# A change to a kernel

A Trainium2 kernel in raw Bass. Each change is traced through the code before it is run; then its result is given, and at the end why.

## The inputs

From the reference program:

~~~python
D_MODEL = 2048
BATCH = 1
SEQ = 256
DEPTH = 2
N_MIXERS = 4
HEAD_DIM = 128
GROUP_WIDTH = D_MODEL // N_MIXERS
MIX_WIDTH = N_MIXERS * GROUP_WIDTH
N_HEADS = GROUP_WIDTH // HEAD_DIM
Q_BLOCK = 128
ROPE_THETA = 10000.0
RMS_EPS = 1e-6
NEG_INF = -1e30
CMP_LEN = 32
CMP_STRIDE = 16
CMP_HIDDEN = HEAD_DIM
SEL_LEN = 64
SEL_TOPN = 16
WINDOW = 512
FORCED_BONUS = 1e6
MLA_Q_RANK = 384
MLA_KV_RANK = 128
MLA_NOPE = 128
MLA_ROPE = 64
MLA_V = 128
IN_WIDTH = sum(width for _, width in IN_SPLITS)
DEPTH_2 = 1
HEAD_DIM_2 = 64
A_HEADS = 8
A_WIDTH = A_HEADS * HEAD_DIM_2
DILATED_PAIRS = ((128, 1), (512, 4), (2048, 16))
B_WIDTH = 512
CONV_WIDTH = 31
C_Q_HEADS = 16
C_KV_HEADS = 2
C_WIDTH = C_Q_HEADS * HEAD_DIM_2
C_WINDOW = 128
MIX_WIDTH_2 = A_WIDTH + B_WIDTH + C_WIDTH
IN_WIDTHS = (A_WIDTH, A_WIDTH, A_WIDTH,
             B_WIDTH, B_WIDTH,
             C_WIDTH, C_KV_HEADS * HEAD_DIM_2, C_KV_HEADS * HEAD_DIM_2)
IN_WIDTH_2 = sum(IN_WIDTHS)
BLOCK = 128
EPS = 1e-6
def setup_inputs(seed=0):
    out = dict(first_inputs(seed))
    for name, value in second_inputs(seed + 1).items():
        if name != "x":
            out[name + "_2"] = value
    return out
def setup_inputs(seed=0):
    import zlib
    import numpy as np
    out = dict(_drawn_inputs(seed))
    spreads = {}
    factors = {'nsa_cmp_pos_k': 22.356,
     'nsa_cmp_pos_v': 6.719,
     'mla_q_norm_g': 8.0,
     'mla_kv_norm_g': 7.518,
     'norm1_g_2': 8.0,
     'a_q_g_2': 8.0,
     'a_k_g_2': 8.0,
     'conv_b_2': 25.149,
     'conv_ln_g_2': 45.393,
     'conv_ln_b_2': 43.131,
     'c_q_g_2': 8.0,
     'c_k_g_2': 8.0,
     'c_sinks_2': 149.316,
     'norm2_g_2': 6.082}
    for name, (base, spread) in spreads.items():
        noise = np.random.default_rng([zlib.crc32(name.encode()), seed]).standard_normal(out[name].shape)
        drawn = base * np.exp(spread * noise) if base else spread * noise
        out[name] = jnp.asarray(drawn.astype(out[name].dtype))
    for name, factor in factors.items():
        out[name] = (out[name] * factor).astype(out[name].dtype)
    return out
~~~

## The kernel

This version passes the check below. Parts that the changes do not touch are left out, as marked.

~~~python
from contextlib import ExitStack
import numpy as np
import concourse.bass as bass
from concourse import mybir
P = 128
F32 = mybir.dt.float32
F32R = mybir.dt.float32r
BF16 = mybir.dt.bfloat16
ALU = mybir.AluOpType
ACT = mybir.ActivationFunctionType
AX = mybir.AxisListType.X
LAYERS = 2
DM = 2048
T = 256
TB = T // P
# ... lines 16 to 19 left out
HD = 128
# ... lines 21 to 28 left out
GN = 512
RAW_SLOTS = 4
SPLIT_SLOTS = 4
# ... lines 32 to 36 left out
N_SMALL = sum(w for _, w in SMALL_COLUMNS)
GROUPS = (
# ... lines 39 to 67 left out
        self.weight, self.pieces, self.kts, self.layout = weight, pieces, kts, layout
        self.pair, self.operand, self.ktiles, self.first, self.last = pair, operand, ktiles, first, last
        self.n = sum(w for _, w in pieces)
        self.after_mid = None
        self.after = None
        self.by_rows = False
def slots_of(units):
    return [units[i:i + SLOT_UNITS] for i in range(0, len(units), SLOT_UNITS)]
def input_units(weight, groups):
    def unit(name, pieces, g, layout, j):
        source, pieces = ("w_small", ((0, N_SMALL),)) if name == "nsa_win_small" else (weight, pieces)
        return Unit(source, pieces, (2 * j, 2 * j + 1), layout, g % 2, "x", KT, j == 0, j == KT // 2 - 1)
    return [unit(name, pieces, g, layout, j) for g, (name, pieces, layout) in enumerate(groups)
            for j in range(KT // 2)]
def output_unit(weight, g, pair, last_pair, first_pair=0):
    return Unit(weight, ((g * GN, GN),), (2 * pair, 2 * pair + 1), "t", g % 2, "mix", KT,
                pair == first_pair, pair == last_pair)
def with_compress_units(slots):
    units = [Unit("cmp_w1", ((0, 4 * HD),), (2 * j, 2 * j + 1), "cmp", None, "cmp",
                  CMP_STRIDE, j == 0, j == CMP_STRIDE // 2 - 1) for j in range(CMP_STRIDE // 2)]
    for first, slot in zip((0, SLOT_UNITS), CMP_SLOTS):
        slots[slot] = [u for pair in zip(slots[slot], units[first:first + SLOT_UNITS]) for u in pair]
    return slots
def output_slots():
    units = [output_unit("w_out", g, pair, 7) for g in range(DM // GN) for pair in range(8)]
    units[6].after_mid = NG * 2
    units[-1].by_rows = True
    return slots_of(units)
# ... lines 96 to 100 left out
    slots = [early(0, 4, 5), early(1, 4, 5), early(0, 6, 7) + early(1, 6), early(1, 7), early(2, 4, 5, 6),
             early(2, 7), early(3, 4), early(3, 5, 6, 7) + late(0, 0, 1), late(0, 2, 3) + late(1, 0, 1),
             late(1, 2, 3), late(2, 0, 1, 2, 3), late(3, 0, 1), late(3, 2, 3)]
    slots[7][3].after_mid = 22
    slots[8][0].after = "conv_rows2"
    slots[8][2].after_mid = 23
# ... lines 107 to 109 left out
LAYER_SLOTS = with_compress_units(slots_of(input_units("w_in", GROUPS))) + output_slots()
WIN_SLOTS = NG * 2
NSLOT = len(LAYER_SLOTS)
LAYER_UNITS = sum(len(s) for s in LAYER_SLOTS)
SLOTS_2 = slots_of(input_units("w_in_2", GROUPS_2)) + output_slots_2()
WIN_SLOTS_2 = len(GROUPS_2) * 2
NSLOT_2 = len(SLOTS_2)
UNITS_2 = sum(len(s) for s in SLOTS_2)
CONV_UNIT = sum(len(s) for s in SLOTS_2[:WIN_SLOTS_2 + 8]) + 1
FFN_STEPS = DFF // GN
# ... lines 120 to 125 stand in the diff
    def page(size, *names):
        nonlocal off
        for n in names:
            at[n] = off
# ... lines 130 to 142 left out
    page(16 * kb, "raw")
    page(16 * kb, "wh")
    page(16 * kb, "wl")
# ... lines 146 to 222 left out
def build(nc, d, out):
    with ExitStack() as ctx:
# ... lines 225 to 228 left out
        def sem(name):
            return ctx.enter_context(nc.semaphore(name))
        raw = sb("raw", [P, RAW_SLOTS, 2, GN])
        wh = sb("wh", [P, SPLIT_SLOTS, 2, GN], F32R)
        wl = sb("wl", [P, SPLIT_SLOTS, 2, GN], F32R)
# ... lines 234 to 321 left out
        ah, al = sb("ah", [P, FFN_KT, T], F32R), sb("al", [P, FFN_KT, T], F32R)
        xn3 = sb("xn3", [P, DM])
        silu, act_a = sb("silu", [P, TB, 512]), sb("act", [P, TB, 512])
        psum = ctx.enter_context(nc.psum_tensor("psum", [P, 8, 512], F32))
        acc = [psum[:, 0:2, :], psum[:, 2:4, :]]
        accf = [a.rearrange("p b c -> p (b c)") for a in acc]
        st = psum[:, 4:8, :].rearrange("p b c -> p (b c)")
        all_banks = psum[:, :, :].rearrange("p b c -> p (b c)")
        raw_loaded = [sem(f"raw_loaded{i}") for i in range(RAW_SLOTS)]
        hi_done = sem("hi_done")
        lo_done = sem("lo_done")
        unit_used = sem("unit_used")
        stage_done = sem("stage_done")
        act_mid_done = sem("act_mid_done")
        dve_mid_done = sem("dve_mid_done")
        named = {}
        def s(name):
            if name not in named:
                named[name] = sem(name)
# ... lines 341 to 346 stand in the diff
        layer_loads = sem("layer_loads")
        w2_loaded = sem("w2_loaded")
        bias_loaded = sem("bias_loaded")
        post_g_loaded = sem("post_g_loaded")
        block2_loads = sem("block2_loads")
        out_stored = sem("out_stored")
        norm_g_loaded = sem("norm_g_loaded")
        ffn_high = sem("ffn_high")
        CONSTS = [(ident_b[:, :], "c_ident_b"), (tri_up[:, :], "c_tri_up"), (neg_tri[:, :], "c_neg_tri"),
                  (causal_b[:, :], "c_causal_b"), (strict_t_b[:, :], "c_strict_t_b"),
                  (keep_t_b[:, :], "c_keep_t_b"), (cos_t[:, :, :], "c_cos"), (sin_t[:, :, :, :], "c_sin"),
                  (cos_m[:, :, :], "c_cos_m"), (sin_m[:, :, :, :], "c_sin_m"), (row_ok, "c_row_ok"),
                  (cmp_mask_b[:, :], "c_cmp_mask_b"), (cos_c[0:NCMP, :], "c_cos_c"),
# ... lines 360 to 364 left out
        BIAS_GROUPS = [g for g, (_, _, layout) in enumerate(GROUPS) if layout == "t"]
        BIAS_DMAS = [len(GROUPS[g][1]) for g in BIAS_GROUPS]
        BIAS_TOTAL = sum(BIAS_DMAS)
        def rows(weight, l):
            if weight in ("w_in", "w_out", "w_small", "cmp_w1"):
                return d[weight][bass.ds(l, 1), :, :].rearrange("a k n -> (a k) n")
            return d[weight][0, :, :]
        def weight_src(unit, l, c0, w):
            m = rows(unit.weight, l)
            v = m.rearrange("(t p) n -> p t n", p=P)
            return v[:, unit.kts[0]:unit.kts[-1] + 1, c0:c0 + w]
        operands = {"x": (xh, xl), "mix": (mh, ml), "mix2": (mh2, ml2), "act": (ah, al)}
        class Place:
            def __init__(self, units, slots, loads, once, single):
                self.units, self.slots, self.loads, self.once, self.single = units, slots, loads, once, single
        loads_before = [[0] * RAW_SLOTS]
        n_units = 0
        for slot in LAYER_SLOTS:
            for unit in slot:
                row = list(loads_before[-1])
                row[n_units % RAW_SLOTS] += len(unit.pieces)
# ... lines 386 to 390 left out
        def after(units, slots):
            return Place(LAYERS * LAYER_UNITS + units, LAYERS * NSLOT + slots,
                         [LAYERS * q + units // RAW_SLOTS for q in LAYER_PIECES], 1, True)
        def pieces_loaded(place, n):
            within = n // RAW_SLOTS + 1 if place.single else loads_before[n + 1][n % RAW_SLOTS]
            return 16 * (place.loads[n % RAW_SLOTS] + within)
        wait_passed = {name: sem(f"{name}_wait_passed") for name in ("sp", "pe", "act", "dve", "pool")}
        def stand_alone(eng, name):
            eng.sem_inc(wait_passed[name], 1)
        def load_unit(sp, place, n, unit, src):
            sp.wait_ge(lo_done, place.units + n + 1)
            stand_alone(sp, "sp")
            off = 0
            for piece, (c0, w) in enumerate(unit.pieces):
                sp.dma_start(raw[:, n % RAW_SLOTS, 0:len(unit.kts), off:off + w], src(unit, c0, w))\
                    .then_inc(raw_loaded[n % RAW_SLOTS], 16)
                off += w
        def split_high(place, n, unit):
            act = nc.scalar
            act.wait_ge(raw_loaded[n % RAW_SLOTS], pieces_loaded(place, n))
            act.wait_ge(unit_used, place.units + n + 1)
            k = len(unit.kts)
            act.activation(wh[:, n % SPLIT_SLOTS, 0:k, 0:unit.n], raw[:, n % RAW_SLOTS, 0:k, 0:unit.n],
                           ACT.Copy).then_inc(hi_done, 1)
        def split_low(place, n, unit):
            dve = nc.vector
            dve.wait_ge(hi_done, place.units + n + 1)
            k = len(unit.kts)
# ... lines 419 to 432 stand in the diff
                    o, lhsT = psum[0:2 * CMP_ROWS, 7, :], cmpT[:, b, 0:2 * CMP_ROWS]
                    pe.matmul(o, lhsT, wh[:, slot, kk, :], start=unit.first and kk == 0, stop=False)
                    ins = pe.matmul(o, lhsT, wl[:, slot, kk, :], start=False, stop=unit.last and kk == 1)
                ins.then_inc(unit_used, 1)
                return
            ah_, al_ = operands[operand or unit.operand]
            out_ = acc[unit.pair]
            if unit.by_rows:
                for tb in range(TB):
                    tok = slice(tb * P, (tb + 1) * P)
                    for kk, kt in enumerate(unit.kts):
                        o, hi_w, lo_w = out_[:, tb, 0:unit.n], wh[:, slot, kk, 0:unit.n], wl[:, slot, kk, 0:unit.n]
                        pe.matmul(o, ah_[:, kt, tok], hi_w, start=False, stop=False)
                        pe.matmul(o, ah_[:, kt, tok], lo_w, start=False, stop=False)
                        ins = pe.matmul(o, al_[:, kt, tok], hi_w, start=False, stop=kk == len(unit.kts) - 1)
# ... lines 448 to 453 stand in the diff
                if unit.layout == "t":
                    for tb in range(TB):
                        tok = slice(tb * P, (tb + 1) * P)
                        o = out_[:, tb, 0:unit.n]
                        pe.matmul(o, ah_[:, kt, tok], hi_w, start=first, stop=False)
                        pe.matmul(o, ah_[:, kt, tok], lo_w, start=False, stop=False)
                        ins = pe.matmul(o, al_[:, kt, tok], hi_w, start=False, stop=last)
                else:
                    for j in range(H):
                        o = accf[unit.pair][:, j * T:(j + 1) * T]
                        f = slice(j * P, (j + 1) * P)
                        pe.matmul(o, hi_w[:, f], ah_[:, kt, :], start=first and j % 2 == 0, stop=False,
                                  skip_group_check=True)
                        pe.matmul(o, lo_w[:, f], ah_[:, kt, :], start=False, stop=False, skip_group_check=True)
                        ins = pe.matmul(o, hi_w[:, f], al_[:, kt, :], start=False, stop=last,
                                        skip_group_check=True)
            ins.then_inc(unit_used, 1)
        def pe_stage(place, h, stage):
            pe = nc.tensor
            pe.wait_ge(act_mid_done, place.slots + h + 1)
            pe.wait_ge(dve_mid_done, place.slots + h + 1)
            stand_alone(pe, "pe")
            if stage is nothing:
# ... lines 477 to 479 left out
        def act_mid(place, h, units, mid):
            act = nc.scalar
            act.wait_ge(unit_used, SPLIT_SLOTS + place.units + units)
# ... lines 483 to 486 left out
        def dve_mid(place, h, units, mid):
            dve = nc.vector
            dve.wait_ge(unit_used, SPLIT_SLOTS + place.units + units)
            dve.wait_ge(stage_done, place.slots + h + 2)
            stand_alone(dve, "dve")
            mid()
            dve.drain().then_inc(dve_mid_done, 1)
        def nothing():
            pass
        def score_places():
            for h in range(4):
                yield h, 1, st[:, h * 256:(h + 1) * 256], 256, h % 2 == 0
# ... lines 499 to 577 left out
        def dve_rope(src, dst, tmp, cos, sin, m, half, parts=P):
# ... lines 579 to 604 left out
        def pool_rstd(count, name, parts, sums=sq_sums, rstd=rstd):
# ... lines 606 to 608 left out
            for part, width in parts:
                pool.tensor_scalar(out=sums[:, part], in0=sums[:, part], scalar1=1.0 / width, scalar2=EPS,
                                   op0=ALU.mult, op1=ALU.add).then_inc(s(name + "_ms"), 1)
            pool.wait_ge(s(name + "_ms"), count * len(parts))
            stand_alone(pool, "pool")
            lo_, hi_ = min(part.start for part, _ in parts), max(part.stop for part, _ in parts)
            pool.tensor_tensor(out=rstd[:, lo_:hi_], in0=sums[:, lo_:hi_],
                               in1=minus_half.to_broadcast([P, hi_ - lo_]), op=ALU.pow).then_inc(s(name + "_rstd"), 1)
        def pool_norm(place, name):
            pool_rstd(TB * (place.once - 1) + 1, name, [(slice(0, 1), DM)], x_sums, x_rstd)
            pool_rstd(TB * place.once, name, [(slice(1, TB), DM)], x_sums, x_rstd)
        def conv_taps(a, b):
            for j in range(a, b):
                for ct in range(4):
                    src, w = conv_h[:, ct, j:j + T], conv_wT[:, ct, j:j + 1]
                    if j == 0:
                        nc.vector.tensor_scalar(out=conv_y[:, ct, :], in0=src, scalar1=w, scalar2=conv_b[:, ct:ct + 1],
                                                op0=ALU.mult, op1=ALU.add)
                    else:
                        nc.vector.scalar_tensor_tensor(out=conv_y[:, ct, :], in0=src, scalar=w, in1=conv_y[:, ct, :],
                                                       op0=ALU.mult, op1=ALU.add)
                nc.vector.drain()
        def wait_x(eng, name, updates, b):
            if name == "pre" and updates == 0:
                eng.wait_ge(x_loaded[b], 16)
            else:
                eng.wait_ge(x_ready, BLOCKS * (updates - 1) + b + 1)
        def act_norm(name, scratch, updates, tb):
            act = nc.scalar
            for b in range(BLOCKS if updates <= LAYERS else 1):
                wait_x(act, name, updates, b)
            act.activation(scratch[:, :], x[:, tb, :], ACT.Square, accum_out=x_sums[:, tb:tb + 1])
            act.drain().then_inc(s(name + "_sums"), 1)
        def turn_x(kts, dst, col0):
            for kt in kts:
                for tb in range(TB):
                    c = col0 + (kt - kts[0]) * T + tb * P
                    ins = nc.tensor.transpose(dst[:, c:c + P], x[:, tb, kt * P:(kt + 1) * P], ident[:, :])
                if kt % 2:
                    yield ins
        EARLY_KT = 12
# ... lines 650 to 663 stand in the diff
            return nc.vector.scalar_tensor_tensor(out=xl[:, kt, :], in0=src, scalar=norm_g[:, kt:kt + 1],
                                                  in1=xh[:, kt, :].bitcast(F32), op0=ALU.mult, op1=ALU.subtract)
        def act_operand(place, name, part):
            nc.scalar.wait_ge(s(name + "_turned"), PARTS * (place.once - 1) + part + 1)
            for kt in (2 * part, 2 * part + 1):
                ins = x_high(kt, all_banks[:, x_column(kt):x_column(kt) + T])
            ins.then_inc(s(name + "_high"), 1)
        def dve_operand(place, name, part):
            nc.vector.wait_ge(s(name + "_high"), PARTS * (place.once - 1) + part + 1)
            for kt in (2 * part, 2 * part + 1):
                ins = x_low(kt, all_banks[:, x_column(kt):x_column(kt) + T])
            ins.then_inc(s(name + "_operand"), 1)
        EARLY_UNITS = 3
        def act_first(place, name, updates, scratch, units):
            nc.scalar.wait_ge(norm_g_loaded, 16 * (updates + 1))
            if updates:
# ... lines 680 to 688 stand in the diff
                ahead = n + 1 if updates else n
                if ahead < PARTS:
                    split_high(place, ahead, units[ahead])
                act_operand(place, name, n)
        def dve_first(place, name, updates, units, update, last_group):
            nc.vector.wait_ge(norm_g_loaded, 16 * (updates + 1))
            def operand(n):
                dve_operand(place, name, n)
# ... lines 697 to 705 stand in the diff
                return
            update(0)
            operand(0)
            operand(1)
            update(1)
            split(3)
            last_group()
            operand(2)
            operand(3)
            update(2)
            split(4)
            split(5)
            operand(4)
            operand(5)
            update(3)
            split(6)
            operand(6)
            split(7)
            operand(7)
        def pe_idle_products(n, wide=True):
            for _ in range(n):
                if wide:
                    nc.tensor.matmul(acc[0][:, 0, 0:384].rearrange("p (a c) -> p a c", a=3), ident_b[:, :],
                                     over(causal_b[:, :], 3), start=True, stop=True, skip_group_check=True)
                else:
                    nc.tensor.matmul(acc[0][:, 0, 0:P], ident[:, :], ident[:, :], start=True, stop=True,
                                     skip_group_check=True)
# ... lines 733 to 744 stand in the diff
                for tb in range(TB):
                    ins = pe.transpose(st[:, bank * 512 + j * T + tb * P:bank * 512 + j * T + (tb + 1) * P],
                                       o[:, tb, j * P:(j + 1) * P], ident[:, :])
            return ins
        def act_mix_high(place, name, hi, kt0, bank):
            nc.scalar.activation(hi[:, kt0:kt0 + 4, :].rearrange("p k t -> p (k t)"),
                                 st[:, bank * 512:bank * 512 + 1024], ACT.Copy).then_inc(s(name + "_mix_high"), 1)
        def dve_mix_low(place, name, hi, lo, kt0, bank):
            nc.vector.wait_ge(s(name + "_mix_high"), place.once)
            nc.vector.tensor_tensor(out=lo[:, kt0:kt0 + 4, :].rearrange("p k t -> p (k t)"),
                                    in0=st[:, bank * 512:bank * 512 + 1024],
                                    in1=hi[:, kt0:kt0 + 4, :].rearrange("p k t -> p (k t)").bitcast(F32),
                                    op=ALU.subtract)
        FFN_UNITS, FFN_SLOTS = 16, 3
        FFN_SLOT_ENDS = (4, 8, 16)
        def ffn_place(i):
            a = after(UNITS_2, NSLOT_2)
            return Place(a.units + i * FFN_UNITS, a.slots + i * FFN_SLOTS,
                         [q + i * (FFN_UNITS // RAW_SLOTS) for q in a.loads], 1, True)
        def down_place(i):
            a = after(UNITS_2 + FFN_STEPS * FFN_UNITS, NSLOT_2 + FFN_STEPS * FFN_SLOTS + 1)
            return Place(a.units + i * 2 * DOWN_UNITS, a.slots + i * 2,
                         [q + i * (2 * DOWN_UNITS // RAW_SLOTS) for q in a.loads], 1, True)
        def gate_up_units():
            return [Unit(w, ((0, GN),), (2 * j, 2 * j + 1), "t", i, "x", KT, j == 0, j == KT // 2 - 1)
                    for i, w in enumerate(("w_gate_2", "w_up_2")) for j in range(KT // 2)]
        def down_units(g):
            return [Unit("w_down_2", ((0, GN),), kts, "t", g, "act", FFN_KT, j == 0, j == 23)
                    for j, kts in enumerate(DOWN_KTS)]
        block = ctx.enter_context(nc.Block())
        @block.sync
        def _(sp):
# ... lines 777 to 793 stand in the diff
                        n += 1
            place, n = after(0, 0), 0
            for slot in SLOTS_2:
                for unit in slot:
                    load_unit(sp, place, n, unit, layer_src(0))
                    n += 1
            with sp.Fori(0, FFN_STEPS) as i:
                place = ffn_place(i)
                for n, unit in enumerate(gate_up_units()):
                    load_unit(sp, place, n, unit, lambda unit, c0, w: rows(unit.weight, 0).rearrange(
                        "(t p) n -> p t n", p=P)[:, unit.kts[0]:unit.kts[-1] + 1, bass.ds(i * GN, GN)])
            with sp.Fori(0, 2) as i:
                place = down_place(i)
                for g in range(2):
                    for j, unit in enumerate(down_units(g)):
# ... lines 809 to 815 stand in the diff
                pool.dma_start(dst, src, allow_slow_non_contiguous=True).then_inc(signal, 16)
            load(norm_g, d["norm_gains"][0, :, :], norm_g_loaded)
            pool.wait_ge(x_loaded[BLOCKS - 1], 16)
            for dst, name in CONSTS[:POOL_CONSTS]:
                load(dst, d[name], masks_loaded)
            for l in range(LAYERS):
                place = in_layer(l)
                def row(name):
                    return d[name][bass.ds(l, 1), :]
                def mat(name):
                    return d[name][bass.ds(l, 1), :, :].rearrange("a k n -> (a k) n")
                pool.wait_ge(act_mid_done, place.slots + 1)
                pool.wait_ge(dve_mid_done, place.slots + 1)
                pool.wait_ge(stage_done, place.slots + 1)
                def load_bias(i):
                    off = 0
                    for c0, w in GROUPS[BIAS_GROUPS[i]][1]:
                        load(bias[:, off:off + w], row("b_in")[:, c0:c0 + w].to_broadcast([P, w]), bias_loaded)
# ... lines 834 to 838 left out
                for i, c0 in enumerate((0, 512, 3852, 4364)):
                    load(col_bias[:, 4 * i:4 * i + 4],
                         row("b_in")[:, c0:c0 + 512].rearrange("a (t p) -> p (a t)", p=P), layer_loads)
# ... lines 842 to 848 left out
                pool_norm(place, "pre")
                pool.wait_ge(s("pre_operand"), PARTS * place.once)
                load(norm_g, d["norm_gains"][bass.ds(l + 1, 1), :, :].rearrange("a p t -> (a p) t"), norm_g_loaded)
                pool_rstd(place.once, "mla", [(slice(2 * tb + i, 2 * tb + i + 1), width) for tb in range(TB)
                                              for i, width in ((0, 384), (1, 128))])
                for i in range(1, len(BIAS_GROUPS)):
                    pool.wait_ge(dve_mid_done, place.slots + 2 * BIAS_GROUPS[i - 1] + 3)
# ... lines 856 to 863 left out
            def head_rstd(name, n):
                pool_rstd(1, name, [(slice(0, n), 64)])
            pool.wait_ge(act_mid_done, place.slots + 1)
            pool.wait_ge(dve_mid_done, place.slots + 1)
# ... lines 868 to 881 left out
            head_rstd("cq02", 16)
            head_rstd("ck2", 4)
            head_rstd("cq12", 16)
# ... lines 885 to 895 stand in the diff
            pe.sem_inc(stage_done, 1)
            pe.wait_ge(ident_loaded, 16)
            for l in range(LAYERS):
# ... lines 899 to 923 left out
                def mla_values_and_ropes():
                    v_cols = w_ukv[:, :].rearrange("p (h c) -> p h c", h=H)[:, :, 128:256]
                    for tb in range(TB):
                        tok = slice(tb * P, (tb + 1) * P)
                        pe.matmul(st[:, tb * 512:(tb + 1) * 512], cT[:, 3, tok], v_cols, start=True, stop=True)
                        for t in range(3):
                            rope_cols = w_uq[:, t, :].rearrange("p (h c) -> p h c", h=H)[:, :, 128:192]
                            pe.matmul(st[:, 1024 + tb * 256:1024 + (tb + 1) * 256], cT[:, t, tok], rope_cols,
# ... lines 932 to 1042 left out
                def both(first, second):
                    first()
                    return second()
# ... lines 1046 to 1054 left out
                    21: fox_all_scores, 22: lambda: pe_transpose_probs(prob),
                    23: lambda: pe_values([(probT, lambda kb, h: fox_v[:, kb, h * HD:(h + 1) * HD])], bank_pair(0)),
                    24: lambda: pe_turn_mix(o_mix["nsa"], 0), 25: lambda: pe_turn_mix(o_mix["sb"], 0),
                    26: lambda: pe_turn_mix(o_mix["fox"], 0), 28: lambda: pe_turn_mix(o_mix["mla"], 0),
# ... lines 1059 to 1067 stand in the diff
            def turn_conv_weights():
                pe.wait_ge(block2_loads, 16 * BLOCK2_LOADS)
                for j in range(4):
                    ins = pe.transpose(st[:, 1536 + j * TAPS:1536 + (j + 1) * TAPS],
# ... lines 1072 to 1079 left out
            def turn_pairs(src, bank):
                for j in range(4):
                    for tb in range(TB):
                        ins = pe.transpose(st[:, bank * 512 + j * T + tb * P:bank * 512 + j * T + (tb + 1) * P],
                                           src[:, tb, j * P:(j + 1) * P], ident[:, :])
                return ins
            def small_scores(qT, kT, first, mask):
                def place_product(parity, i, blk, start):
                    c = 2 * parity + i
                    half = slice(64 * parity, 64 * parity + 64)
                    c0, n = (c * T, T) if blk else (1024 + c * P, P)
                    j = first + 2 * i + parity
                    pe.matmul(st[:, c0:c0 + n], qT[half, j // 2, blk * P:(blk + 1) * P], kT(j)[half, 0:n],
# ... lines 1093 to 1101 left out
                for h in range(4):
                    for blk, c0, n in ((1, h * T, T), (0, 1024 + h * P, P)):
                        lhsT, rhs = mask(blk)
                        ins = pe.matmul(st[:, c0:c0 + n], lhsT, rhs, start=False, stop=True, skip_group_check=True)
# ... lines 1106 to 1136 left out
            def turn_final_x(kts):
                for ins in turn_x(kts, st, 0):
                    pass
                return ins
            def both(first, second):
                first()
                return second()
# ... lines 1144 to 1156 left out
            for h, slot in enumerate(SLOTS_2):
                for unit in slot:
                    pe_first_operand(place, "first2", n, LAYERS)
                    multiply(place, n, unit, "mix2" if unit.operand == "mix" else None)
# ... lines 1161 to 1168 left out
            def ffn_step(i, first):
                pl = ffn_place(i)
                for n, unit in enumerate(gate_up_units()):
# ... lines 1172 to 1175 left out
                    multiply(pl, n, unit)
                    if n + 1 in FFN_SLOT_ENDS:
                        h = FFN_SLOT_ENDS.index(n + 1)
                        pe_stage(pl, h, turn_act if h == 0 and not first else nothing)
# ... lines 1180 to 1195 stand in the diff
            act.sem_inc(act_mid_done, 1)
            after_unit, after_signal = {}, {}
            act.wait_ge(ident_loaded, 16)
            act.activation(hid_pos, ident[:, 0:2], ACT.Copy)
            def slots_with_mids(place, slots, mids, ahead=nothing):
                act_mid(place, 0, len(slots[0]), mids.get(0, nothing))
                n = len(slots[0]) + len(slots[1])
                for h in range(2, len(slots)):
                    done = n
                    for unit in slots[h]:
                        split_high(place, n, unit)
# ... lines 1207 to 1212 left out
            def next_splits(l):
                layer_follows = l + 1 < LAYERS
                place = in_layer(l + 1) if layer_follows else after(0, 0)
                units = LAYER_SLOTS[0] if layer_follows else SLOTS_2[0]
                for n in range(EARLY_UNITS):
                    split_high(place, n, units[n])
            for l in range(LAYERS):
                place = in_layer(l)
                act_first(place, "pre", l, xn, LAYER_SLOTS[0] + LAYER_SLOTS[1])
                def latent_squares():
                    act.wait_ge(s("latents"), place.once)
                    for tb in range(TB):
                        for i, (a, b) in enumerate(((0, 384), (384, 512))):
# ... lines 1226 to 1228 left out
                def latents_turned():
                    act.wait_ge(layer_loads, 16 * LAYER_LOADS * place.once)
                    for j in range(4):
                        act.activation(cT[:, j, :], st[:, j * T:(j + 1) * T], ACT.Copy,
                                       scale=q_norm[:, j:j + 1] if j < 3 else kv_norm)
                def scaled(dst, src, scale):
                    act.activation(dst, src, ACT.Copy, scale=scale)
                def compressed_high():
                    for i in range(2):
                        act.activation(cmpT[:, :, 16 * i:16 * i + 16],
                                       st[:, 1536 + i * T:1536 + (i + 1) * T].rearrange("p (c b) -> p b c", b=CMP_STRIDE),
                                       ACT.Copy)
# ... lines 1241 to 1354 left out
            def conv_high():
                act.activation(mh2[:, 4:8, :], conv_sq[:, :, :], ACT.Copy).then_inc(s("conv_high2"), 1)
# ... lines 1357 to 1369 left out
            units = gate_up_units()
# ... lines 1371 to 1403 left out
            def ffn_step(i, first):
                pl = ffn_place(i)
# ... lines 1406 to 1422 left out
            for i in range(2):
                pl = down_place(i)
# ... lines 1425 to 1436 left out
        def _(dve):
            def tt(out_, in0, in1, op):
                return dve.tensor_tensor(out=out_, in0=in0, in1=in1, op=op)
            def flat(t):
                return t.rearrange("p a b -> p (a b)")
            dve.sem_inc(lo_done, RAW_SLOTS)
            dve.sem_inc(dve_mid_done, 1)
# ... lines 1444 to 1449 left out
            def update_x(layers):
                def update(b):
                    if layers:
                        dve.wait_ge(s("post_rstd"), layers)
                        parts = 1 if b else 2
                        for part in range(parts):
                            w = GN // parts
                            cols_ = slice(b * GN + part * w, b * GN + (part + 1) * w)
# ... lines 1458 to 1461 left out
                            ins.then_inc(x_ready if part == parts - 1 else s("x_half"), 1)
# ... lines 1463 to 1484 left out
            def next_splits(l):
                layer_follows = l + 1 < LAYERS
                place = in_layer(l + 1) if layer_follows else after(0, 0)
                units = LAYER_SLOTS[0] if layer_follows else SLOTS_2[0]
# ... lines 1489 to 1761 left out
            def add_output(*groups):
                for g in groups:
                    cols_ = slice(g * GN, (g + 1) * GN)
                    tt(x[:, :, cols_], acc[g % 2], x[:, :, cols_], ALU.add)
            def last_output():
                tt(x[:, :, 3 * GN:], acc[1], x[:, :, 3 * GN:], ALU.add).then_inc(x_ready, 1)
# ... lines 1768 to 1771 left out
            units = gate_up_units()
# ... lines 1773 to 1803 left out
            def last_x_low():
                for part in range(2):
                    dve.wait_ge(s("second3_high"), 3 + part)
                    for k in (2 * part, 2 * part + 1):
                        ins = x_low(EARLY_KT + k, st[:, k * T:(k + 1) * T])
                    ins.then_inc(s("second3_operand"), 1)
            def act_low(i):
                dve.wait_ge(ffn_high, i)
                part = bass.ds((i - 1) * 1024, 1024)
                tt(flat(al[:, :, :])[:, part], st[:, 0:1024], flat(ah[:, :, :])[:, part].bitcast(F32), ALU.subtract)
            def up_part():
                dve.wait_ge(s("second3_rstd"), TB)
                for tb in range(TB):
                    dve.scalar_tensor_tensor(out=act_a[:, tb, :], in0=acc[1][:, tb, :], scalar=x_rstd[:, tb:tb + 1],
                                             in1=silu[:, tb, :], op0=ALU.mult, op1=ALU.mult)
            def ffn_step(i, first):
                pl = ffn_place(i)
                for n, unit in enumerate(units):
                    if not (first and n < SLOT_UNITS):
                        split_low(pl, n, unit)
                    if n == SLOT_UNITS and first:
                        last_x_low()
                    elif n == 3 and not first:
                        dve_mid(pl, -1, 0, up_part)
                    elif n == 7:
                        dve_mid(pl, 0, FFN_SLOT_ENDS[0], nothing if first else lambda: act_low(i))
                    elif n == 11:
                        dve_mid(pl, 1, FFN_SLOT_ENDS[1], nothing)
            ffn_step(0, True)
            with dve.Fori(1, FFN_STEPS) as i:
                ffn_step(i, False)
            def down_out(i, g):
                part = slice((2 * i + g) * GN, (2 * i + g + 1) * GN)
                tt(x[:, :, part], acc[g], x[:, :, part], ALU.add)
            for i in range(2):
                pl = down_place(i)
                for n, unit in enumerate(down_units(0) + down_units(1)):
                    split_low(pl, n, unit)
                    if i == 0 and n == SLOT_UNITS - 1:
                        dve_mid(ffn_place(FFN_STEPS), -1, 0, up_part)
                    elif i == 0 and n == 2 * SLOT_UNITS - 1:
                        dve_mid(ffn_place(FFN_STEPS), 0, SLOT_UNITS, lambda: act_low(FFN_STEPS))
                    elif n == SLOT_UNITS - 1:
# ... lines 1847 to 1853 stand in the diff
    def rope(pos, half):
        inv = (np.float32(10000.0) ** (-np.arange(half, dtype=np.float32) / np.float32(half))).astype(np.float32)
        ang = pos.astype(np.float32)[:, None] * inv[None, :]
        co, si = np.cos(ang).astype(np.float32), np.sin(ang).astype(np.float32)
# ... lines 1858 to 1913 left out
~~~

## The check

Each version is built for the chip and then run in the instruction-level simulator with its race detector on. The run must end, and the outputs must be finite and agree with the reference within bounds. A version can fail by a data race, a semaphore race, a deadlock, NaN or inf, wrong values, a read of memory that it has not written, or a refusal by the build. The simulator fills memory that was never written with NaN and refuses most reads of bytes that still belong to an earlier tile.

## Change 1, to the kernel above

~~~diff
--- before.py
+++ after.py
@@ -120,6 +120,7 @@
 FFN_KT = DFF // P
 DOWN_KTS = [(2 * j, 2 * j + 1) for j in range(20)] + [(40 + j,) for j in range(4)]
 DOWN_UNITS = len(DOWN_KTS)
+LAST_ROWS = 4
 def pages(base):
     kb = 1024
     at, off = {}, base
@@ -341,6 +342,7 @@
             return named[name]
         consts_loaded = sem("consts_loaded")
         masks_loaded = sem("masks_loaded")
+        x_first, raw_first, first_high, first_low = sem("x_first"), sem("raw_first"), sem("first_high"), sem("first_low")
         x_loaded = [sem(f"x_loaded{b}") for b in range(BLOCKS)]
         ident_loaded = sem("ident_loaded")
         x_ready = sem("x_ready")
@@ -419,14 +421,15 @@
             dve.tensor_tensor(out=wl[:, n % SPLIT_SLOTS, 0:k, 0:unit.n], in0=raw[:, n % RAW_SLOTS, 0:k, 0:unit.n],
                               in1=wh[:, n % SPLIT_SLOTS, 0:k, 0:unit.n].bitcast(F32),
                               op=ALU.subtract).then_inc(lo_done, 1)
-        def multiply(place, n, unit, operand=None):
+        def multiply(place, n, unit, operand=None, pieces=None):
             pe = nc.tensor
             if unit.after_mid is not None:
                 pe.wait_ge(act_mid_done, place.slots + unit.after_mid + 2)
                 pe.wait_ge(dve_mid_done, place.slots + unit.after_mid + 2)
             if unit.after is not None:
                 pe.wait_ge(s(unit.after), 1)
-            pe.wait_ge(lo_done, RAW_SLOTS + place.units + n + 1)
+            if pieces is None:
+                pe.wait_ge(lo_done, RAW_SLOTS + place.units + n + 1)
             slot = n % SPLIT_SLOTS
             if unit.layout == "cmp":
                 for kk, b in enumerate(unit.kts):
@@ -448,6 +451,8 @@
                     ins.then_inc(s("first_rows") if tb == 0 else unit_used, 1)
                 return
             for kk, kt in enumerate(unit.kts):
+                if pieces is not None:
+                    pieces(kk)
                 first = unit.first and kk == 0
                 last = unit.last and kk == len(unit.kts) - 1
                 hi_w, lo_w = wh[:, slot, kk, 0:unit.n], wl[:, slot, kk, 0:unit.n]
@@ -650,14 +655,19 @@
         def x_column(kt):
             return 2048 + kt % 8 * T
         def pe_turn_block(name, updates, b):
-            if b == 0 and updates:
-                nc.tensor.wait_ge(s("x_half"), updates)
+            if b == 0:
+                if updates:
+                    nc.tensor.wait_ge(s("x_half"), updates)
+                else:
+                    nc.tensor.wait_ge(x_first, 16)
             else:
                 wait_x(nc.tensor, name, updates, b)
             for i, ins in enumerate(turn_x(range(4 * b, 4 * b + 4), all_banks, x_column(4 * b))):
                 ins.then_inc(s(name + "_turned"), 1)
-                if b == 0 and updates and i == 0:
+                if b == 0 and i == 0:
+                    yield
                     wait_x(nc.tensor, name, updates, b)
+            yield
         def x_high(kt, src):
             return nc.scalar.activation(xh[:, kt, :], src, ACT.Copy, scale=norm_g[:, kt:kt + 1])
         def x_low(kt, src):
@@ -680,9 +690,16 @@
                 act_operand(place, name, 0)
                 act_operand(place, name, 1)
             else:
-                for n in range(2):
-                    act_operand(place, name, n)
-                    split_high(place, n, units[n])
+                act = nc.scalar
+                act.wait_ge(raw_first, 16)
+                act.activation(wh[:, 0, 0, :], raw[:, 0, 0, :], ACT.Copy).then_inc(first_high, 1)
+                act.wait_ge(s(name + "_turned"), 1)
+                x_high(0, all_banks[:, x_column(0):x_column(0) + T]).then_inc(s("first_x_high"), 1)
+                x_high(1, all_banks[:, x_column(1):x_column(1) + T]).then_inc(s(name + "_high"), 1)
+                act.wait_ge(raw_loaded[0], 16)
+                act.activation(wh[:, 0, 1, :], raw[:, 0, 1, :], ACT.Copy).then_inc(hi_done, 1)
+                act_operand(place, name, 1)
+                split_high(place, 1, units[1])
             for n in range(2, PARTS):
                 if n >= 6:
                     act_norm(name, scratch, updates, n - 6)
@@ -697,9 +714,20 @@
             def split(n):
                 split_low(place, n, units[n])
             if not updates:
-                for n in range(2):
-                    operand(n)
-                    split(n)
+                dve = nc.vector
+                def first_low_part(kk):
+                    return dve.tensor_tensor(out=wl[:, 0, kk, :], in0=raw[:, 0, kk, :], in1=wh[:, 0, kk, :].bitcast(F32),
+                                             op=ALU.subtract)
+                dve.wait_ge(first_high, 1)
+                first_low_part(0).then_inc(first_low, 1)
+                dve.wait_ge(s("first_x_high"), 1)
+                x_low(0, all_banks[:, x_column(0):x_column(0) + T]).then_inc(s("first_operand"), 1)
+                dve.wait_ge(s(name + "_high"), 1)
+                x_low(1, all_banks[:, x_column(1):x_column(1) + T]).then_inc(s(name + "_operand"), 1)
+                dve.wait_ge(hi_done, 1)
+                first_low_part(1).then_inc(lo_done, 1)
+                operand(1)
+                split(1)
                 for n in range(2, PARTS):
                     split(n)
                     operand(n)
@@ -733,12 +761,36 @@
         def pe_first_operand(place, name, n, updates):
             if n < PARTS:
                 if n == 0:
-                    pe_idle_products(*((18, True) if updates else (14, False)))
+                    pe_idle_products(18, True)
                 for b in {0: (0,), 1: (1,), 3: (2,), 5: (3,)}.get(n, ()):
-                    pe_turn_block(name, updates, b)
+                    for _ in pe_turn_block(name, updates, b):
+                        pass
                 if n == 0:
-                    pe_idle_products(*((8, True) if updates else (12, False)))
+                    pe_idle_products(8, True)
                 nc.tensor.wait_ge(s(name + "_operand"), PARTS * (place.once - 1) + n + 1)
+        def pe_first_units(place, units):
+            pe = nc.tensor
+            pe_idle_products(8, False)
+            block_0 = pe_turn_block("pre", 0, 0)
+            next(block_0)
+            pe_idle_products(6, False)
+            def first(kk):
+                if kk == 0:
+                    pe.wait_ge(first_low, 1)
+                    pe.wait_ge(s("first_operand"), 1)
+                else:
+                    next(block_0)
+                    pe.wait_ge(s("pre_operand"), 1)
+                    pe.wait_ge(lo_done, RAW_SLOTS + 1)
+            def second(kk):
+                if kk == 0:
+                    pe.wait_ge(s("pre_operand"), 2)
+                    pe.wait_ge(lo_done, RAW_SLOTS + 2)
+                else:
+                    for _ in pe_turn_block("pre", 0, 1):
+                        pass
+            multiply(place, 0, units[0], pieces=first)
+            multiply(place, 1, units[1], pieces=second)
         def pe_turn_mix(o, bank):
             pe = nc.tensor
             for j in range(4):
@@ -777,17 +829,25 @@
             def layer_src(l):
                 return lambda unit, c0, w: weight_src(unit, l, c0, w)
             sp.dma_start(ident[:, :], d["c_ident"]).then_inc(ident_loaded, 16)
-            def load_x(b):
-                cols_ = slice(b * GN, (b + 1) * GN)
-                sp.dma_start(x[:, :, cols_], d["x"][0].rearrange("(b p) n -> p b n", p=P)[:, :, cols_])\
-                    .then_inc(x_loaded[b], 16)
+            def load_x(c0, c1, loaded):
+                sp.dma_start(x[:, :, c0:c1], d["x"][0].rearrange("(b p) n -> p b n", p=P)[:, :, c0:c1])\
+                    .then_inc(loaded, 16)
+            def load_first():
+                src = weight_src(LAYER_SLOTS[0][0], 0, *LAYER_SLOTS[0][0].pieces[0])
+                sp.dma_start(raw[:, 0, 0:1, :], src[:, 0:1, :]).then_inc(raw_first, 16)
+                load_x(0, 2 * P, x_first)
+                sp.dma_start(raw[:, 0, 1:2, :], src[:, 1:2, :]).then_inc(raw_loaded[0], 16)
+                load_x(2 * P, GN, x_loaded[0])
             for l in range(LAYERS):
                 place, n = in_layer(l), 0
                 for slot in LAYER_SLOTS:
                     for unit in slot:
-                        if l == 0 and n in (0, 2, 3, 4):
-                            load_x(max(n - 1, 0))
-                        load_unit(sp, place, n, unit, layer_src(l))
+                        if l == 0 and n in (2, 3, 4):
+                            load_x((n - 1) * GN, n * GN, x_loaded[n - 1])
+                        if l == 0 and n == 0:
+                            load_first()
+                        else:
+                            load_unit(sp, place, n, unit, layer_src(l))
                         if l == 0 and n == PARTS - 1:
                             for dst, name in CONSTS[POOL_CONSTS:]:
                                 sp.dma_start(dst, d[name]).then_inc(consts_loaded, 16)
@@ -809,7 +869,11 @@
                         load_unit(sp, place, g * DOWN_UNITS + j, unit, lambda unit, c0, w: rows(unit.weight, 0).rearrange(
                             "(t p) n -> p t n", p=P)[:, unit.kts[0]:unit.kts[-1] + 1,
                                                      bass.ds(i * (2 * GN) + g * GN, GN)])
-            sp.wait_ge(out_stored, 16 * 4)
+            sp.wait_ge(s("last_rows_ready"), 1)
+            sp.dma_start(out[0:P, 3 * GN:], x[:, 0, 3 * GN:]).then_inc(out_stored, 16)
+            sp.wait_ge(dve_mid_done, down_place(1).slots + 3)
+            sp.dma_start(out[P:T, 3 * GN:], x[:, 1, 3 * GN:]).then_inc(out_stored, 16)
+            sp.wait_ge(out_stored, 16 * 5)
         @block.gpsimd
         def _(pool):
             def load(dst, src, signal):
@@ -885,11 +949,10 @@
             head_rstd("aq2", 16)
             head_rstd("ak2", 16)
             pool_norm(place, "second3")
-            with pool.Fori(0, 2) as i:
-                for g in range(2):
-                    pool.wait_ge(dve_mid_done, down_place(i).slots + g + 2)
-                    pool.dma_start(out[:, bass.ds(i * (2 * GN) + g * GN, GN)].rearrange("(b p) n -> p b n", p=P),
-                                   x[:, :, bass.ds(i * (2 * GN) + g * GN, GN)]).then_inc(out_stored, 16)
+            for i, g in ((0, 0), (0, 1), (1, 0)):
+                pool.wait_ge(dve_mid_done, down_place(i).slots + g + 2)
+                cols_ = slice((2 * i + g) * GN, (2 * i + g + 1) * GN)
+                pool.dma_start(out[:, cols_].rearrange("(b p) n -> p b n", p=P), x[:, :, cols_]).then_inc(out_stored, 16)
         @block.tensor
         def _(pe):
             pe.sem_inc(unit_used, SPLIT_SLOTS)
@@ -1059,9 +1122,12 @@
                 }
                 n = 0
                 for h, slot in enumerate(LAYER_SLOTS):
+                    if l == 0 and h == 0:
+                        pe_first_units(place, slot[0:2])
                     for unit in slot:
-                        pe_first_operand(place, "pre", n, l)
-                        multiply(place, n, unit)
+                        if l or n > 1:
+                            pe_first_operand(place, "pre", n, l)
+                            multiply(place, n, unit)
                         n += 1
                     pe_stage(place, h, stages.get(h, nothing))
             place = after(0, 0)
@@ -1180,16 +1246,35 @@
             ffn_step(0, True)
             with pe.Fori(1, FFN_STEPS) as i:
                 ffn_step(i, False)
+            def down_last(pl):
+                units = list(enumerate(down_units(1)))[DOWN_UNITS - LAST_ROWS:]
+                for tb in range(TB):
+                    tok = slice(tb * P, (tb + 1) * P)
+                    for j, unit in units:
+                        n, (kt,) = DOWN_UNITS + j, unit.kts
+                        o, hi_w, lo_w = acc[1][:, tb, :], wh[:, n % SPLIT_SLOTS, 0, :], wl[:, n % SPLIT_SLOTS, 0, :]
+                        if tb == 0:
+                            pe.wait_ge(lo_done, RAW_SLOTS + pl.units + n + 1)
+                        pe.matmul(o, ah[:, kt, tok], hi_w, start=False, stop=False)
+                        pe.matmul(o, ah[:, kt, tok], lo_w, start=False, stop=False)
+                        ins = pe.matmul(o, al[:, kt, tok], hi_w, start=False, stop=unit.last)
+                        if tb:
+                            ins.then_inc(unit_used, 1)
+                    if tb == 0:
+                        ins.then_inc(s("last_first_rows"), 1)
             for i in range(2):
                 pl = down_place(i)
                 for g in range(2):
-                    for j, unit in enumerate(down_units(g)):
+                    last_rows = LAST_ROWS if i == 1 and g == 1 else 0
+                    for j, unit in enumerate(down_units(g)[:DOWN_UNITS - last_rows]):
                         if i == 0 and g == 0 and unit.kts[0] == FFN_KT - 4:
                             pe.wait_ge(act_mid_done, down_place(0).slots + 1)
                             pe.wait_ge(dve_mid_done, down_place(0).slots + 1)
                         multiply(pl, g * DOWN_UNITS + j, unit)
                         if i == 0 and g == 0 and j == SLOT_UNITS - 1:
                             pe_stage(ffn_place(FFN_STEPS), 0, turn_act)
+                    if last_rows:
+                        down_last(pl)
                     pe_stage(pl, g, nothing)
         @block.scalar
         def _(act):
@@ -1847,7 +1932,11 @@
                         dve_mid(pl, -1, 0, lambda: down_out(0, 1))
                     elif n == DOWN_UNITS + SLOT_UNITS - 1:
                         dve_mid(pl, 0, DOWN_UNITS, lambda: down_out(i, 0))
-            dve_mid(down_place(1), 1, 2 * DOWN_UNITS, lambda: down_out(1, 1))
+            def last_out(tb):
+                return tt(x[:, tb, 3 * GN:], acc[1][:, tb, :], x[:, tb, 3 * GN:], ALU.add)
+            dve.wait_ge(s("last_first_rows"), 1)
+            last_out(0).then_inc(s("last_rows_ready"), 1)
+            dve_mid(down_place(1), 1, 2 * DOWN_UNITS, lambda: last_out(1))
 def constants():
     bf16 = mybir.dt.np(BF16)
     i, j = np.arange(P)[:, None], np.arange(P)[None, :]
~~~

### Trace

1. The hunks in order:
   - `LAST_ROWS = 4`.
   - Four semaphores: `x_first`, `raw_first`, `first_high`, `first_low`.
   - `multiply` gains `pieces`, which replaces the `lo_done` wait and is called once per `kk`.
   - `pe_turn_block` becomes a generator; block 0 waits on `x_first` in layer 0.
   - `act_first` and `dve_first` handle unit 0 and k-tiles 0 and 1 in halves (raw/wh/wl slot 0, xh/xl, bank 4).
   - `pe_first_operand` drops its narrow idle products; `pe_first_units` issues units 0 and 1.
   - SP splits the first x and raw loads, and stores the last 512 output columns by row block.
   - Pool stores three column groups instead of four.
   - PE calls the new functions; `down_last` reorders the last four down units (banks 2 and 3).
   - DVE adds the last group in two row blocks.

2. First loads. SP issues raw row 0 to `raw_first`, x columns 0..255 to `x_first`, raw row 1 to `raw_loaded[0]`, and x columns 256..511 to `x_loaded[0]`. Does `raw_loaded[0]` still total the same? If unit 0 has one piece, the old count was 16 and the new one is 16. The unit 4 load then brings 32, as `pieces_loaded` expects. The GROUPS lines are left out. `load_first` copies `pieces[0]` over all of raw's `GN` = 512 columns, which agrees with one 512-wide piece. The dropped SP wait was `lo_done >= 1`, already met by DVE's initial 4, and no earlier printed instruction uses raw slot 0.

3. x columns 0..255 now have only `x_first`. `act_norm` waits on `x_loaded[0..3]` yet reads all of `x[:, tb, :]`. Is that unordered? ACT earlier passes `s("pre_turned") >= 1`. PE increments that on a transpose issued after `wait_ge(x_first, 16)`. The DMA therefore precedes ACT's read through PE.

4. The generator by hand, layer 0, b = 0. The first `next` waits on `x_first`, transposes k-tiles 0 and 1 (columns 0..255) into bank 4, sets turned to 1 and yields. The second waits on `x_loaded[0]`, transposes tiles 2 and 3 into bank 5, sets turned to 2 and reaches the final `yield`. Printed callers with updates drain it with `for _ in`. `x_column(0)` is 2048, so tiles 0,1 are bank 4, 2,3 bank 5, 4,5 bank 6 and 6,7 bank 7. Idle products write bank 0. No PE write enters bank 4 while it is being read.

5. Unit 0 on the engines.
   - ACT: `raw_first`, wh[0,0], `first_high` 1; turned 1, xh[0], `first_x_high` 1; xh[1], `pre_high` 1; `raw_loaded[0]` 16, wh[0,1], `hi_done` 1.
   - DVE: `first_high`, wl[0,0], `first_low` 1; `first_x_high`, xl[0], `first_operand` 1; `pre_high` 1, xl[1], `pre_operand` 1; `hi_done` 1, wl[0,1], `lo_done` 4 + 1 = 5.
   - PE kk 0 needs `first_low` and `first_operand`; kk 1 transposes tiles 2 and 3, then needs `pre_operand` 1 and `lo_done` 5.

   Every operand half has its producer and a wait. DVE's raw reads follow the DMAs through ACT's increments. norm_g is covered by the waits at the head of both functions.

6. Is there a cycle? ACT's `act_operand(1)` needs turned 2, which PE gives before its kk 1 waits. DVE's `operand(1)` needs high 2, which ACT gives; `split(1)` gives `lo_done` 6. PE's second unit kk 0 needs `pre_operand` 2 and `lo_done` 6. Block 1 is then transposed before kk 1, giving turned 4. `x_loaded[1]` is loaded by SP at n = 2, whose wait is `lo_done >= 3`. ACT part 2 needs turned 3. No cycle appears. Block 2 overwrites banks 4 and 5 at n = 3, after PE has passed `pre_operand` 3, so tiles 0..3 have been read.

7. Two engines in one bank: after `first_x_high`, DVE's `x_low(0)` reads bank 4 while ACT's `x_high(1)` may read columns 256..511 of that bank. Nothing orders these two. The old `act_operand` finished both tiles of a bank before signalling. The Trainium skill's PSUM page states that even two reads of one bank by ScalarE and VectorE raise a collision on silicon. The destinations are disjoint, and both accesses to the bank are reads of stable data. In the check's terms, whether a read-read pair counts as a bank conflict is open; no value or data dependence is broken in a simulator that tracks only conflicts involving a write. The risk stays open.

8. Idle products: `pe_idle_products(8, False)` reads ident after `ident_loaded`. The wide form, which needs causal_b, occurs only with updates, as before. Unit 0's first product has start true, so the bank 0 leftovers vanish.

9. Down tail. `DOWN_UNITS` is 24, so n = 44..47 and split slots 0..3 are distinct. ACT's split of n = 47 needs `unit_used >= units + 48`; the initial 4 plus 44 finished units gives exactly that, so all four units can be resident before any is released. Each has one k-tile, so `(kt,)` unpacks. For tb 0 PE waits on each unit's `lo_done`; the tb 1 pass reuses the same data and increments `unit_used` four times, keeping the total 48. Both banks were started at j = 0, and stop is set for each tb on unit 47.

10. DVE waits on `last_first_rows`, then reads acc[1] tb 0, bank 2, while PE writes bank 3. The TensorE page gives in-order matmul completion, so the last tb 0 matmul covers earlier ones. `dve_mid` then waits on all `unit_used` and `stage_done` slots + 3, given by the last `pe_stage`, which needs only the h = 0 mids. No deadlock.

11. Stores. SP reads x tb 0 after the add's own increment, and tb 1 after `dve_mid_done` slots + 3, the old value for g = 1. Pool does three stores at slots + 2, + 3 and next slots + 2. The total is 5 × 16 = 80, matching `out_stored, 16 * 5`; only full completion can reach it, so sharing the semaphore is harmless. The columns are disjoint.

12. Eight new semaphores are made in all; the page limit is 256, and the total in use cannot be formed from the printed lines. No buffer grows.

13. Counts, coverage and progress all close. The riskiest new access is DVE's bank 4 read beside ACT's: the data are protected by `wait_ge(s("first_x_high"), 1)`, but the bank is not exclusive. As both are reads, a pass is the likelier forecast, with a bank conflict as the main alternative.

Verdict before the run: it passes the check (chance of passing: 66 in 100).

### Result

The version failed with a data race.

~~~text
PsumBankConflict: PSUM bank conflict (core 0): DVE READ(psum) and the earlier Activation READ(psum) both use PSUM bank 4, partitions 0-31, and nothing orders them: the earlier instruction is Activation instruction #4 and engine DVE is only synchronized with Activation instructions through #3.
Prior Instruction I-11329 : ACT Activation out=[dt.float32r@xh_53_set+256:[[4096, 128], [1, 256]]] in=[dt.float32@psum_set+2304:[[4096, 128], [1, 256]], 0, dt.float32@small_55_set+37:[[256, 128], [1, 1]], 0] func=ActivationFunctionType.Copy  update:S[pre_high]++1
Current Instruction I-13951 : DVE TensorScalarPtr wait:S[first_x_high]>=1 out=[dt.float32r@xl_54_set:[[4096, 128], [1, 256]]] in=[dt.float32@psum_set+2048:[[4096, 128], [1, 256]], dt.float32@small_55_set+36:[[256, 128], [1, 1]], dt.float32@xh_53_set:[[4096, 128], [1, 256]]] op0=AluOpType.mult reverse0=False op1=AluOpType.subtract reverse1=False apply_transpose=False is_tensor_scalar_addr=False is_scalar_tensor_tensor=True is_tensor_tensor_scan=False negate_second_output=False  update:S[first_operand]++1
~~~

## Trying a fix

Step 7 found it: ACT's `x_high(1)`, at `psum_set+2304`, is Activation instruction #4, while DVE's `x_low(0)` waits on `first_x_high`, covering only through #3. DVE must wait for `pre_high` 1; this keeps ACT unblocked and unit 0's products split.

~~~diff
--- before.py
+++ after.py
@@ -695,5 +695,5 @@
                 act.activation(wh[:, 0, 0, :], raw[:, 0, 0, :], ACT.Copy).then_inc(first_high, 1)
                 act.wait_ge(s(name + "_turned"), 1)
-                x_high(0, all_banks[:, x_column(0):x_column(0) + T]).then_inc(s("first_x_high"), 1)
+                x_high(0, all_banks[:, x_column(0):x_column(0) + T])
                 x_high(1, all_banks[:, x_column(1):x_column(1) + T]).then_inc(s(name + "_high"), 1)
                 act.wait_ge(raw_loaded[0], 16)
@@ -721,7 +721,6 @@
                 dve.wait_ge(first_high, 1)
                 first_low_part(0).then_inc(first_low, 1)
-                dve.wait_ge(s("first_x_high"), 1)
+                dve.wait_ge(s(name + "_high"), 1)
                 x_low(0, all_banks[:, x_column(0):x_column(0) + T]).then_inc(s("first_operand"), 1)
-                dve.wait_ge(s(name + "_high"), 1)
                 x_low(1, all_banks[:, x_column(1):x_column(1) + T]).then_inc(s(name + "_operand"), 1)
                 dve.wait_ge(hi_done, 1)
~~~

With the wait on `pre_high` 1, both ACT reads of bank 4 precede both DVE reads, as in `act_operand` and `dve_operand`. ACT reaches that increment from `pre_turned` 1 alone, so no cycle appears, and no count that is still waited on changes. In the tail, DVE reads bank 2 while PE writes bank 3. The remaining risk is a later fault that this first one hid, in the stores or in lines left out. Chance of passing: 87 in 100.

The patched version failed with a semaphore race.

~~~text
SemaphoreRace: SP (I-1936) increments semaphore 127:out_stored from 48 to 64 and is not ordered after Pool (I-16469)'s wait for it >= 48, which can be met by Pool (I-2157) (incremented it to 16), Pool (I-2159) (incremented it to 32), Pool (I-2161) (incremented it to 48) and also by Pool (I-2159) (incremented it to 32), Pool (I-2161) (incremented it to 48) and this update: on hardware the wait may pass after either.
~~~

### A second try, on top of the first

The bank conflict no longer shows; a second fault that it hid does. Pool's three stores raise `out_stored` to 16, 32 and 48, and Pool waits for at least 48. No printed Pool line makes that wait, so it is likely made where the block ends. Change 1 moved the last column group to SP, whose two stores also add 16 each to `out_stored`. SP's increment is ordered neither after Pool's wait nor after all three Pool increments, so two of Pool's stores and one of SP's also make 48. Step 11 called the sharing harmless because it weighed only SP's wait for 80. SP's stores need a semaphore of their own, `last_stored`: SP then waits for 48 and for 32.

~~~diff
--- before.py
+++ after.py
@@ -870,8 +870,9 @@
                                                      bass.ds(i * (2 * GN) + g * GN, GN)])
             sp.wait_ge(s("last_rows_ready"), 1)
-            sp.dma_start(out[0:P, 3 * GN:], x[:, 0, 3 * GN:]).then_inc(out_stored, 16)
+            sp.dma_start(out[0:P, 3 * GN:], x[:, 0, 3 * GN:]).then_inc(s("last_stored"), 16)
             sp.wait_ge(dve_mid_done, down_place(1).slots + 3)
-            sp.dma_start(out[P:T, 3 * GN:], x[:, 1, 3 * GN:]).then_inc(out_stored, 16)
-            sp.wait_ge(out_stored, 16 * 5)
+            sp.dma_start(out[P:T, 3 * GN:], x[:, 1, 3 * GN:]).then_inc(s("last_stored"), 16)
+            sp.wait_ge(out_stored, 16 * 3)
+            sp.wait_ge(s("last_stored"), 16 * 2)
         @block.gpsimd
         def _(pool):
~~~

Only Pool's three stores now raise `out_stored`, so every wait for 48 needs all of them, and `last_stored` reaches 32 only through both SP stores. All five stores are still awaited. One semaphore is added, while `first_x_high` is no longer created, so the total stays that of the first failing version, which reached the simulator. A further fault at the end of the run is possible, but the printed counts close. Chance of passing: 90 in 100.

The patched version passed the check.

The run confirms the two repairs together; the first was also run without the second, the second only on top of the first, and the patched version was not run on a chip. The patch cures both faults and gives up the overlap of DVE's `x_low(0)` with ACT's `x_high(1)`. "From `pre_turned` 1 alone" is false: ACT first waits for `norm_g_loaded` and `raw_first`. Placing Pool's wait "where the block ends" was a guess.

## Why change 1 failed

The Trainium skill's PSUM page gives the first rule: two engines may not access one bank and quadrant together, even to read disjoint columns. It measured ScalarE read with VectorE read colliding on 20 of 20 executes, mostly with wrong data; a chip is exposed whenever the reads overlap. Before, `act_operand` signalled only after both tiles.

Second rule: an increment that a wait did not count, but that could also help to meet it, must follow the wait or the increments counted. Before, only Pool's stores raised `out_stored`.

The trace in hindsight. Step 7 found the exact pair and then let it go: "whether a read-read pair counts as a bank conflict is open". It assumed a checker that might track only conflicts involving a write, which no printed line supports, while the page cited in the same step includes reads against reads.

Step 13 repeated the error by turning "both are reads" into grounds for a pass, although it also said that the bank was not exclusive. "The data are protected" was too strong too, since that page says colliding readers mostly get wrong data.

Step 11 tested the shared `out_stored` against one wait, SP's for 80, and called the sharing harmless. The second run refused it for a smaller wait on Pool, so step 13's "Counts, coverage and progress all close" was false for `out_stored`. Giving each issuing engine's stores their own semaphore, as the patched version does, removes the question.

Step 6 has a small slip. `load_x` for `x_loaded[1]` stands before `load_unit` at n = 2, so it follows n = 1's wait, `lo_done >= 2`, not `lo_done >= 3`. That does not create a cycle.

To carry over. When a change splits a handoff through PSUM between two engines into smaller pieces, compute the bank and quadrants of each piece and require every access by one engine to be ordered, one way or the other, against every access by the other engine to the same bank and quadrant, even when both only read disjoint columns. When it moves stores to another engine, give them their own semaphore.
